# A change to a kernel

A Trainium2 kernel in raw Bass. Each change is traced through the code before it is run; then its result is given, and at the end why.

## The inputs

From the reference program:

~~~python
D_MODEL = 1024
BATCH = 1
SEQ = 256
DEPTH = 2
POOL_WINDOWS = (2, 4, 8, 16)
POOL_WIDTH = 512
POOL_GROUP = POOL_WIDTH // len(POOL_WINDOWS)
N_HEADS = 8
HEAD_DIM = 64
ATTN_WIDTH = N_HEADS * HEAD_DIM
MOBA_BLOCK = 256
MOBA_TOP_K = 3
Q_CHUNK = 64
ROPE_THETA = 10000.0
N_BRANCH = 2
IN_WIDTH = POOL_WIDTH + 3 * ATTN_WIDTH + N_BRANCH * D_MODEL
D_FF = 2816
EPS = 1e-6
NEG = -1e30
GRID_W = 64
NA_HEADS = 8
NA_HEAD_DIM = 64
NA_WIN_ROWS = 8
NA_WIN_COLS = 16
NA_W = NA_HEADS * NA_HEAD_DIM
RET_HEADS = 4
RET_QK_DIM = 128
RET_V_DIM = 256
RET_CHUNK = 128
RET_QK_W = RET_HEADS * RET_QK_DIM
RET_V_W = RET_HEADS * RET_V_DIM
ROPE_BASE = 10000.0
IN_SIZES = (NA_W, NA_W, NA_W, RET_QK_W, RET_QK_W, RET_V_W, RET_V_W, D_MODEL, D_MODEL)
IN_SPLITS = tuple(int(s) for s in np.cumsum(IN_SIZES)[:-1])
D_IN = int(sum(IN_SIZES))
CONV_W = 3
PLE_DIM = 256
LN_EPS = 1e-5
GN_EPS = 1e-6
DEEPNORM_ALPHA = (2.0 * DEPTH) ** 0.25
DEEPNORM_BETA = (8.0 * DEPTH) ** -0.25
def setup_inputs(seed=0):
    out = dict(first_inputs(seed))
    for name, value in second_inputs(seed + 1).items():
        if name != "x":
            out[name + "_2"] = value
    return out
def setup_inputs(seed=0):
    import zlib
    import numpy as np
    out = dict(_drawn_inputs(seed))
    spreads = {}
    factors = {'q_norm': 4.513,
     'k_norm': 4.336,
     'na_rpb_2': 59.161,
     'ret_decay_f_2': 24.512,
     'ret_decay_b_2': 24.624,
     'w_branch_a_2': 2.713,
     'conv_b_2': 8.0}
    for name, (base, spread) in spreads.items():
        noise = np.random.default_rng([zlib.crc32(name.encode()), seed]).standard_normal(out[name].shape)
        drawn = base * np.exp(spread * noise) if base else spread * noise
        out[name] = __import__('jax').numpy.asarray(drawn.astype(out[name].dtype))
    for name, factor in factors.items():
        out[name] = (out[name] * factor).astype(out[name].dtype)
    return out
~~~

## The kernel

This version passes the check below. Parts that the changes do not touch are left out, as marked.

~~~python
from contextlib import ExitStack
import numpy as np
import concourse.bass as bass
from concourse import mybir
F32 = mybir.dt.float32
F32R = mybir.dt.float32r
ACT = mybir.ActivationFunctionType
ALU = mybir.AluOpType
P = 128
T = 256
D = 1024
DT = D // P
TT = T // P
# ... lines 14 to 16 left out
HEADS, HEAD_DIM = 8, 64
HALVES = HEADS // 2
WINDOWS = (2, 4, 8, 16)
POOL_EDGE = max(WINDOWS)
RET_HEADS, RET_QK, RET_V = 4, 128, 256
GRID_W, NA_ROWS, NA_COLS = 64, 8, 16
# ... lines 23 to 32 left out
SLOTS = 3
CHUNK = 2048
# ... lines 35 to 58 left out
    def __init__(self, sem, hybrid, second=0, setup=0, between=0):
        self.sem = sem
        self.per = (hybrid, second)
        self.before = (setup, setup + DEPTH * hybrid + between)
# ... lines 63 to 65 left out
    def at(self, signal, n):
        return self.layer * signal.per[self.kind] + (signal.before[self.kind] + n)
    def uses(self, c, turn=0):
        return self.layer * USES[self.kind] + (self.kind * DEPTH * USES[0] + c // SLOTS) + turn
def ffn_walk(eng, c0, step):
    for n, (kind, i) in enumerate((("A", 0), ("B", 0), ("A", 1), ("B", 1), ("D", 0))):
        step(kind, i, c0 + n, 0)
    with eng.Fori(0, PAIRS - 3) as turn:
        for n, (kind, lag) in enumerate((("A", 0), ("B", 0), ("D", 1))):
            step(kind, turn + (2 - lag), c0 + 5 + n, turn)
    for n, (kind, lag) in enumerate((("A", 0), ("B", 0), ("D", 1))):
        step(kind, PAIRS - 1 - lag, c0 + FFN_CHUNKS - 4 + n, 0)
    step("D", PAIRS - 1, c0 + FFN_CHUNKS - 1, 0)
def hybrid_and_neighbourhood_kernel(nc, xT, stream, cols1, cols2, pool_w, pT, rpb, consts, out):
    ctx = ExitStack()
    with ctx:
# ... lines 82 to 85 left out
        def signal(name, hybrid, second=0, setup=0, between=0):
            return Signal(sem(name), hybrid, second, setup, between)
        raw = sb("raw", [P, SLOTS, CHUNK])
        w_hi = sb("w_hi", [P, SLOTS, CHUNK], F32R)
        w_lo = sb("w_lo", [P, SLOTS, CHUNK], F32R)
# ... lines 91 to 96 left out
        br_hi, br_lo = br_parts[:, 0, :, :], br_parts[:, 1, :, :]
# ... lines 98 to 109 left out
        rs = sb("rs", [P, TT])
# ... lines 111 to 131 left out
        v_tok = area1
# ... lines 133 to 146 left out
        ret_v = area3[:, :, :].rearrange("p f t -> p (f t)").rearrange("p (a n) -> p a n", a=TT)
        ret_turn = ret_v[:, :, 3 * T:4 * T]
# ... lines 149 to 156 left out
        banks = [ctx.enter_context(nc.psum_tensor(f"bank{b}", [P, 2, T], F32)) for b in range(4)]
        gate_two = ctx.enter_context(nc.psum_tensor("gate_two", [P, 2, 2, T], F32))
# ... lines 159 to 163 left out
        def flat(ap):
            return ap.rearrange("p a t -> p (a t)")
        def piece(j):
            return slice(j * CHUNK // HALVES, (j + 1) * CHUNK // HALVES)
        def by_piece(last, s, pieces):
            return [pieces] * (HALVES - 1) + [last[s]]
        front, rear = slice(0, CHUNK // 2), slice(CHUNK // 2, CHUNK)
# ... lines 171 to 179 left out
        earlier = konst[:, K_DIST + TT * T:K_DIST + 2 * TT * T]
# ... lines 181 to 205 left out
        rs_ready = signal("rs_ready", 3)
# ... lines 207 to 217 left out
        up_mid = signal("up_mid", 0, PAIRS)
        up_left = signal("up_left", 0, PAIRS)
        up_taps = signal("up_taps", 0, PAIRS)
        prod_ready = signal("prod_ready", 2 * PAIRS, PAIRS)
        hid_hi_ready = signal("hid_hi_ready", 2 * PAIRS, PAIRS)
        hid_ready = signal("hid_ready", 2 * PAIRS, PAIRS)
# ... lines 224 to 229 stand in the diff
        qk_var_ready = signal("qk_var_ready", 4)
        qk_rs_ready = signal("qk_rs_ready", 4)
        k_cols_ready = signal("k_cols_ready", 2)
        k_spread = signal("k_spread", 2)
        k_normed = signal("k_normed", 2)
        qk_turned = [signal(f"qk_turned{b}", *(2 * 16 * P // half for half in TURN)) for b in range(2)]
        qk_sin = signal("qk_sin", 4, 4)
        qk_cos = signal("qk_cos", 4, 4)
        qk_ready = signal("qk_ready", 4, 4)
# ... lines 239 to 309 left out
        def _(sp):
# ... lines 311 to 327 left out
            for j in range(HALVES):
# ... lines 329 to 332 left out
                sp.dma_start(out[:, j * 2 * T:(j + 1) * 2 * T], flat(x[:, 2 * j:2 * j + 2, :])).then_inc(out_done, 16)
            sp.wait_ge(out_done, HALVES * 16)
        @block.gpsimd
        def _(pool):
# ... lines 337 to 350 left out
            def norm(here, n):
                pool.wait_ge(ms_ready.sem, here.at(ms_ready, n + 1))
                power(rs[:, :], ms[:, :]).then_inc(rs_ready.sem, 1)
# ... lines 354 to 356 left out
            def layer_norm(here, n):
                first_sum(here, n)
                pool.wait_ge(ln_var.sem, here.at(ln_var, n + 1))
                power(rs[:, :], ms[:, :]).then_inc(ln_rs.sem, 1)
            for layer in range(DEPTH):
# ... lines 362 to 383 left out
                for b in range(2):
                    first = sums[b][:, b:4:2, 0:POOL_EDGE]
                    pool.tensor_tensor(first, first, edge[:, b:4:2, :], ALU.mult).then_inc(pool_step.sem, 1)
# ... lines 387 to 395 left out
            def load_tables(l, n):
                pool.dma_start(area4[:, :], rpb[bass.ds(l, 1)].rearrange("a p n -> (a p) n")).then_inc(bias_in, 16)
                pool.dma_start(flat(ple_in[:, :, :]), pT[bass.ds(l, 1)].rearrange("a p n -> (a p) n")
# ... lines 399 to 401 left out
                rows = area4[:, :].rearrange("p (m c) -> p m c", c=GRID_W)
                for r in range(0, HEADS * ROW_STEPS, MASK_ROWS):
                    some = rows[:, r:r + MASK_ROWS, :]
# ... lines 405 to 441 left out
        def _(act):
            def split_hi(s, uses):
                act.wait_ge(raw_full[s], (uses + 1) * 16)
                act.activation(w_hi[:, s, :], raw[:, s, :], ACT.Copy).then_inc(hi_ready[s], 1)
            def split_hi_part(s, cols, uses):
                act.wait_ge(raw_full[s], (uses + 1) * 16)
                return act.activation(w_hi[:, s, cols], raw[:, s, cols], ACT.Copy)
# ... lines 449 to 455 left out
            def norm_input(here, n, gains, pairs):
                if n == 0:
                    act.wait_ge(col1_in, 16)
                for j in pairs:
                    act.wait_ge(x_ready.sem, here.at(x_ready, HALVES * (n - 1) + j + 1))
                    for k in (2 * j, 2 * j + 1):
                        act.activation(br_hi[:, k, :], x[:, k, :], ACT.Copy, scale=gains[:, k:k + 1]).then_inc(xg_hi.sem, 1)
                    if n:
                        squares(n, j)
            def norm_mean(here, n):
                act.wait_ge(ss_ready.sem, here.at(ss_ready, n + 1))
                if n == 1:
                    act.activation(floor[:, :], means[n][:, 0:TT], ACT.Identity, bias=floor0, scale=HEAD_DIM * EPS
                                   ).then_inc(floor_set.sem, 1)
                    act.wait_ge(floor_set.sem, here.at(floor_set, 1))
                    act.activation(k_floor[:, :], floor[:, :], ACT.Copy, scale=1.0 / HEAD_DIM)
                act.activation(ms[:, :], means[n][:, 0:TT], ACT.Identity, bias=eps6).then_inc(ms_ready.sem, 1)
            def lower_half(out, pair):
                return act.activation(out, pair[:, :, 1, :], ACT.Copy)
            def hidden_upper(here, n, place=hid_hi):
                act.wait_ge(prod_ready.sem, here.at(prod_ready, n + 1))
                act.activation(place[:, 0:2, :], hidden, ACT.Copy).then_inc(hid_hi_ready.sem, 1)
            def ffn(here, c0, f):
# ... lines 479 to 482 left out
                def step(kind, i, c, turn):
# ... lines 484 to 499 left out
                    if kind == "D" and c < final - 1:
# ... lines 501 to 504 left out
            def softmax_exp(here, h, keys, scale):
                act.wait_ge(nmax_ready.sem, here.at(nmax_ready, h + 1))
                b = h % 2
                for a in range(TT):
                    part = soft[:, b, a, 0:keys[a]]
                    e = act.activation(part, part, ACT.Exp, bias=stat[:, b, 2 + a:3 + a], scale=scale(a),
                                       accum_out=stat[:, b, 4 + a:5 + a])
                e.then_inc(exp_ready.sem, 1)
            def turn_halves(here, n, two):
                half, place = TURN[here.kind], turned_places[here.kind][n % 2]
                if n >= 2:
                    act.wait_ge(qk_ready.sem, here.at(qk_ready, n - 1))
# ... lines 517 to 519 left out
            def weights_out(here, h, keys):
# ... lines 521 to 524 left out
                act.activation(flat(softT[:, h % 2, :, :])[:, 0:n], flat(banks[6][:, :, :])[:, 0:n], ACT.Copy
                               ).then_inc(pT_ready.sem, 1)
            def attention_out(here, j):
                act.wait_ge(pv_done.sem, here.at(pv_done, 2 * j + 2))
                act.activation(att_hi[:, j, :], banks[7][:, j % 2, :], ACT.Copy).then_inc(att_hi_ready.sem, 1)
            def merged_upper(here, merged, upper, j):
                act.wait_ge(merged_ready.sem, here.at(merged_ready, j + 1))
                act.activation(upper[:, 2 * j:2 * j + 2, :], merged[:, 2 * j:2 * j + 2, :], ACT.Copy
                               ).then_inc(merged_hi.sem, 1)
            def split_hi_piece(s, j):
                act.wait_ge((piece_full[s] + [raw_full[s]])[j], 16)
                act.activation(w_hi[:, s, piece(j)], raw[:, s, piece(j)], ACT.Copy
                               ).then_inc(by_piece(hi_ready, s, piece_hi[s])[j], 1)
            for j in range(HALVES):
                act.dma_start(flat(x[:, 2 * j:2 * j + 2, :]), xT[:, j * 2 * T:(j + 1) * 2 * T]).then_inc(x_in[j], 16)
# ... lines 540 to 547 left out
                squares(0, j)
            for layer in range(DEPTH):
                here = Place(0, layer)
                cur = col1[:, layer, :]
                split_hi(2, here.uses(2))
                ffn(here, 0, 0)
                norm_input(here, 1, cur[:, C_MIX:C_MIX + DT], range(HALVES))
# ... lines 555 to 560 stand in the diff
                        col = C_Q if m < 2 else C_K
                        act.activation(qk[:, 2 * m:2 * m + 2, :], bank[:, :, :], ACT.Copy, scale=cur[:, col:col + 1]
                                       ).then_inc(mix_evac.sem, 1)
# ... lines 564 to 576 stand in the diff
                        turn_halves(here, p, qk[:, 2 * p:2 * p + 2, :])
                    if m == 0:
                        split_after(here, c)
                    if m == 1:
                        norm_mean(here, 1)
                    if 1 <= m < 5:
                        p = m - 1
                        act.wait_ge(qk_ms.sem, here.at(qk_ms, m))
                        for a in range(TT):
                            at = a * 2 * HEADS + 4 * p
                            least, scale = (floor[:, a:a + 1], float(HEAD_DIM)) if p < 2 else (k_floor[:, a:a + 1], 1.0)
                            e = act.activation(qk_var[:, a, 4 * p:4 * p + 4], banks[0][:, 0, at:at + 4], ACT.Identity,
                                               bias=least, scale=scale)
                        e.then_inc(qk_var_ready.sem, 1)
                    if m == 10:
                        act.wait_ge(pool_y.sem, here.at(pool_y, 1))
                        for g in range(4):
                            act.activation(in_hi[:, g, :], banks[g // 2][:, g % 2, :], ACT.Copy,
                                           scale=cur[:, C_SCALE + g:C_SCALE + g + 1]).then_inc(pool_hi.sem, 1)
# ... lines 596 to 619 left out
                    if m in (3, 4):
# ... lines 621 to 624 left out
                        act.activation(k_cols[:, :, :].rearrange("p a (h d) -> p a h d", d=HEAD_DIM),
                                       qk_rs[:, :, 4 * p:4 * p + 4].unsqueeze(3).broadcast_to([P, TT, 4, HEAD_DIM]), ACT.Copy
# ... lines 627 to 635 left out
            act.activation(steps[1], steps[0], ACT.Exp, scale=-1.0).then_inc(decay_scal, 1)
            act.wait_ge(decay_scal, 2)
            act.activation(steps[2], steps[1], ACT.Ln, bias=1.0).then_inc(decay_scal, 1)
            for layer in range(DEPTH):
# ... lines 640 to 645 left out
                def shifted_upper(n, col_b):
                    for k in range(DT):
                        act.wait_ge(ln_scaled.sem, here.at(ln_scaled, DT * n + k + 1))
                        act.activation(br_hi[:, k, :], work[:, k, :], ACT.Identity,
# ... lines 650 to 656 left out
                    if n == 1:
                        act.wait_ge(x_new.sem, here.at(x_new, DT))
                    for j in pairs:
                        act.wait_ge(c_ready.sem, here.at(c_ready, HALVES * n + j + 1))
                        act.activation(work[:, 2 * j:2 * j + 2, :], x[:, 2 * j:2 * j + 2, :], ACT.Square
                                       ).then_inc(c_sq.sem, 1)
# ... lines 663 to 669 stand in the diff
                    bank = banks[4 + m % 2 if m < 38 else m % 2]
                    if m < 4:
# ... lines 672 to 679 stand in the diff
                        if m == 6:
                            act.wait_ge(dist_ready.sem, here.at(dist_ready, RET_HEADS))
# ... lines 682 to 691 stand in the diff
                        act.activation(silu_g[:, 2 * (m - 14):2 * (m - 13), :], bank[:, :, :], ACT.Silu
                                       ).then_inc(mix_evac.sem, 1)
                    elif m < 22 or 24 <= m < 28:
                        j = m - 18 if m < 22 else m - 24
                        if m == 24:
                            act.wait_ge(branch_evac.sem, here.at(branch_evac, 2))
                        act.activation(gates2[:, 2 * j:2 * j + 2, :], bank[:, :, :], ACT.Sigmoid).then_inc(mix_evac.sem, 1)
                    elif m >= 38:
# ... lines 700 to 702 left out
                        act.activation(ple_gate[:, j % 2, :], flat(bank[:, :, :]), ACT.Sigmoid).then_inc(mix_evac.sem, 1)
# ... lines 704 to 713 left out
                    if 0 <= m - 18 < RET_HEADS:
# ... lines 715 to 717 left out
                        act.activation(in_hi[:, 2 * h:2 * h + 2, :], silu_g[:, 2 * h:2 * h + 2, :], ACT.Copy
                                       ).then_inc(ret_hi.sem, 1)
                    if m == 24:
                        act.wait_ge(ple_in_sem, (layer + 1) * 16)
                        act.activation(ple_hi[:, :, :], ple_in[:, :, :], ACT.Copy).then_inc(ple_split_hi.sem, 1)
                    if 28 <= m < 31:
                        split_after(here, m)
                        merged_upper(here, merged2, br_hi, m - 28)
                    elif m == 31:
                        merged_upper(here, merged2, br_hi, m - 28)
# ... lines 728 to 749 left out
                def step(kind, i, c, turn):
# ... lines 751 to 753 left out
                    if kind == "A":
                        lower_half(up_gate, gate_two).then_inc(gate_part.sem, 1)
                        act.wait_ge(gate_sum.sem, here.at(gate_sum, i + 1))
                        for a in range(2):
                            mid = cur[:, bass.ds(i * 2 + (C_TAP + FT + a), 1)]
                            add = cur[:, bass.ds(i * 2 + (C_CONVB + a), 1)]
                            e = act.activation(glu_a[:, a, :], up_gate[:, a, :], ACT.Identity, bias=add, scale=mid)
                        e.then_inc(gate_act.sem, 1)
                    if kind == "B":
# ... lines 763 to 770 left out
                        for a in range(2):
                            mid = cur[:, bass.ds(i * 2 + (C_TAP + FT + FT // 2 + a), 1)]
                            add = cur[:, bass.ds(i * 2 + (C_CONVB + FT // 2 + a), 1)]
                            e = act.activation(glu_b[:, a, :], whole[:, a, :], ACT.Identity, bias=add, scale=mid)
# ... lines 775 to 783 left out
                    if kind == "D" and c < CHUNKS[1] - 2:
# ... lines 785 to 800 left out
            for k in range(DT - 2):
                act.wait_ge(last_scaled, k // 2 + 1)
                act.activation(x[:, k, :], work[:, k, :], ACT.Identity, bias=cur[:, C_B2 + k:C_B2 + k + 1],
                               scale=cur[:, C_G2 + k:C_G2 + k + 1]).then_inc(x_new.sem, 1)
        @block.vector
        def _(dve):
            def split_lo(s, uses):
                dve.wait_ge(hi_ready[s], uses + 1)
                dve.tensor_tensor(w_lo[:, s, :], raw[:, s, :], w_hi[:, s, :].bitcast(F32), ALU.subtract
                                  ).then_inc(lo_ready[s], 1)
            def split_lo_part(s, cols):
                return dve.tensor_tensor(w_lo[:, s, cols], raw[:, s, cols], w_hi[:, s, cols].bitcast(F32), ALU.subtract)
# ... lines 813 to 818 left out
            def xg_lower(here, n, gains, pairs):
                for k in range(2 * pairs[0], 2 * pairs[-1] + 2):
                    dve.wait_ge(xg_hi.sem, here.at(xg_hi, DT * (n - 1) + k + 1))
                    dve.scalar_tensor_tensor(out=br_lo[:, k, :], in0=x[:, k, :], scalar=gains[:, k:k + 1],
                                             in1=br_hi[:, k, :].bitcast(F32), op0=ALU.mult, op1=ALU.subtract
                                             ).then_inc(xg_ready.sem, 1)
            def sum_squares(here, n):
                first = squares_of[n][:, 0:2, :]
                for j in range(1, HALVES):
# ... lines 828 to 830 left out
                    dve.tensor_tensor(first, first, squares_of[n][:, 2 * j:2 * j + 2, :], ALU.add).then_inc(sq_sum.sem, 1)
# ... lines 832 to 845 left out
            def ffn(here, c0, f, n_next, next_gains):
# ... lines 847 to 853 left out
                def product(i):
                    dve.wait_ge(up_scaled.sem, here.at(up_scaled, i + (f * PAIRS + 1)))
                    dve.wait_ge(gate_act.sem, here.at(gate_act, i + (f * PAIRS + 1)))
                    dve.tensor_tensor(hidden, glu_a, glu_b, ALU.mult).then_inc(prod_ready.sem, 1)
                def step(kind, i, c, turn):
# ... lines 859 to 861 left out
                    if c == c0 + 2:
# ... lines 863 to 865 left out
                        product(0)
# ... lines 867 to 874 left out
                    if kind == "B":
                        dve.wait_ge(up_part.sem, here.at(up_part, i + (f * PAIRS + 1)))
                        add_upper(glu_b, up_two).then_inc(up_sum.sem, 1)
                        if c != c0 + 1:
                            scaled_up(i)
                            dve.wait_ge(hid_ready.sem, here.at(hid_ready, i + f * PAIRS))
                            product(i)
                    if c == final - 2:
                        hidden_lower(here, f * PAIRS + PAIRS - 1, att_hi, att_lo)
                    if kind == "D" and c < final - 1:
# ... lines 885 to 901 left out
            def softmax_scores(here, h, keys, added, scale=None):
# ... lines 903 to 913 left out
                if scale is None:
                    e = dve.tensor_scalar(low, top, -1.0, None, ALU.mult)
                else:
                    e = dve.scalar_tensor_tensor(out=low, in0=top, scalar=-1.0, in1=scale, op0=ALU.mult, op1=ALU.mult)
                e.then_inc(nmax_ready.sem, 1)
            def softmax_weights(here, h, keys):
# ... lines 920 to 923 left out
                for a in range(TT):
                    part = soft[:, b, a, 0:keys[a]]
                    e = dve.tensor_scalar(part, part, stat[:, b, 6 + a:7 + a], None, ALU.mult)
# ... lines 927 to 930 left out
            def turn_pairs(here, n, two, cos, sin):
# ... lines 932 to 938 left out
                dve.tensor_tensor(two, two, turned, ALU.add).then_inc(qk_ready.sem, 1)
# ... lines 940 to 942 left out
            def split_lo_piece(s, j):
                dve.wait_ge(*((piece_hi[s], j + 1) if j < HALVES - 1 else (hi_ready[s], 1)))
                dve.tensor_tensor(w_lo[:, s, piece(j)], raw[:, s, piece(j)], w_hi[:, s, piece(j)].bitcast(F32), ALU.subtract
# ... lines 946 to 953 left out
            for layer in range(DEPTH):
# ... lines 955 to 957 left out
                for m in range(MIX1):
# ... lines 959 to 976 left out
                    if 3 <= m < 7:
# ... lines 978 to 980 left out
                        if p >= 2:
                            dve.wait_ge(qk_ready.sem, here.at(qk_ready, p + 1))
# ... lines 983 to 991 left out
                    if m in (16, 17):
                        if m == 16:
                            dve.wait_ge(sig_ready.sem, here.at(sig_ready, 1))
                        for a in range(2):
                            f = 4 * (m - 16) + 2 * a
                            part = merged1[:, f:f + 2, :]
                            e = dve.tensor_tensor(part, part, banks[f // 2][:, :, :], ALU.mult)
# ... lines 999 to 1003 left out
                    if m == 18:
                        dve.wait_ge(sig_ready.sem, here.at(sig_ready, 2))
                        dve.wait_ge(branch_evac.sem, here.at(branch_evac, 2))
                        for j in range(HALVES):
# ... lines 1008 to 1012 left out
                            part = gates1[1][:, f:f + 2, :]
                            dve.tensor_tensor(part, part, banks[(4, 5, 2, 3)[j]][:, :, :], ALU.mult
                                              ).then_inc(part_ready.sem, 1)
                            dve.wait_ge(part_ready.sem, here.at(part_ready, j + 1))
                            dve.tensor_tensor(merged1[:, f:f + 2, :], merged1[:, f:f + 2, :], part, ALU.add
# ... lines 1018 to 1042 left out
            for layer in range(DEPTH):
# ... lines 1044 to 1073 left out
                def square_sums(n, pairs):
                    first = work[:, 0:2, :]
                    for j in pairs:
# ... lines 1077 to 1079 left out
                        dve.tensor_tensor(first, first, work[:, 2 * j:2 * j + 2, :], ALU.add).then_inc(csq_sum.sem, 1)
# ... lines 1081 to 1097 left out
                def layer_norm(n, col, col_b):
                    def shifted_lower(k):
                        dve.wait_ge(xs_hi.sem, here.at(xs_hi, DT * n + k + 1))
                        dve.scalar_tensor_tensor(out=br_lo[:, k, :], in0=work[:, k, :],
                                                 scalar=cur[:, col_b + k:col_b + k + 1],
                                                 in1=br_hi[:, k, :].bitcast(F32), op0=ALU.add, op1=ALU.subtract
# ... lines 1104 to 1115 left out
                for m in range(MIX2):
# ... lines 1117 to 1126 left out
                    if 0 <= m - 15 < RET_HEADS:
# ... lines 1128 to 1132 left out
                        dve.scalar_tensor_tensor(out=flat(softT[:, h % 2, :, :]), in0=flat(banks[2 + h % 2][:, :, :]),
# ... lines 1134 to 1161 left out
                    if m in (22, 23):
                        for a in range(2):
                            f = 4 * (m - 22) + 2 * a
                            if a == 0:
                                dve.wait_ge(mix_evac.sem, here.at(mix_evac, 22))
# ... lines 1167 to 1169 left out
                    if 28 <= m < 32:
                        j = m - 28
                        f = 2 * j
                        part = gates2[:, f:f + 2, :]
                        dve.wait_ge(mix_evac.sem, here.at(mix_evac, 26))
                        dve.tensor_tensor(part, part, banks[j % 2][:, :, :], ALU.mult).then_inc(branch_evac.sem, 1)
                        dve.wait_ge(branch_evac.sem, here.at(branch_evac, 3 + j))
                        dve.tensor_tensor(merged2[:, f:f + 2, :], merged2[:, f:f + 2, :], part, ALU.add
                                          ).then_inc(merged_ready.sem, 1)
                        if j >= 1:
                            merged_lower(here, j - 1, merged2, br_hi, br_lo)
                        if j == HALVES - 1:
                            merged_lower(here, j, merged2, br_hi, br_lo)
# ... lines 1183 to 1197 left out
                    if m >= 38:
                        j = m - 38
                        two = ple_out[:, 2 * j:2 * j + 2, :]
                        dve.wait_ge(mix_evac.sem, here.at(mix_evac, 27 + j))
                        dve.tensor_tensor(flat(two), flat(banks[(4, 5, 2, 3)[j]][:, :, :]), ple_gate[:, j % 2, :], ALU.mult
# ... lines 1203 to 1231 left out
                def taps(out, bank, i, first, left, done, n):
                    for a in range(2):
                        w = cur[:, bass.ds(i * 2 + (first + a), 1)]
                        e = dve.scalar_tensor_tensor(out=out[:, a, 1:T], in0=bank[:, a, 0:T - 1], scalar=w,
                                                     in1=out[:, a, 1:T], op0=ALU.mult, op1=ALU.add)
                    e.then_inc(left.sem, 1)
                    dve.wait_ge(left.sem, here.at(left, n))
                    for a in range(2):
                        w = cur[:, bass.ds(i * 2 + (first + 2 * FT + a), 1)]
                        e = dve.scalar_tensor_tensor(out=out[:, a, 0:T - 1], in0=bank[:, a, 1:T], scalar=w,
                                                     in1=out[:, a, 0:T - 1], op0=ALU.mult, op1=ALU.add)
                    e.then_inc(done.sem, 1)
                def step(kind, i, c, turn):
# ... lines 1245 to 1272 left out
                    if kind == "D" and c < CHUNKS[1] - 2:
# ... lines 1274 to 1303 left out
        def _(pe):
            def take(here, c, turn=0):
                pe.wait_ge(lo_ready[c % SLOTS], here.uses(c, turn) + 1)
            def product(out, whi, wlo, xhi, xlo, start, stop):
                pe.matmul(out, whi, xlo, start=start, stop=False, skip_group_check=True)
                pe.matmul(out, wlo, xhi, start=False, stop=False, skip_group_check=True)
                return pe.matmul(out, whi, xhi, start=False, stop=stop, skip_group_check=True)
            def upper_first(c, outs, upper_there, lower_there):
                s, width = c % SLOTS, len(outs) * P
                for k in range(DT):
                    upper_there(k)
                    for f, out in enumerate(outs):
                        at = k * width + f * P
                        pe.matmul(out, w_lo[:, s, at:at + P], br_hi[:, k, :], start=k == 0 and f % 2 == 0, stop=False,
                                  skip_group_check=True)
                        pe.matmul(out, w_hi[:, s, at:at + P], br_hi[:, k, :], start=False, stop=False,
                                  skip_group_check=True)
                    lower_there(k)
                    for f, out in enumerate(outs):
                        at = k * width + f * P
                        e = pe.matmul(out, w_hi[:, s, at:at + P], br_lo[:, k, :], start=False, stop=k == DT - 1,
                                      skip_group_check=True)
                e.then_inc(w_used[s], 1)
            def features(c, outs, hi, lo, tiles, k_first=None, fresh=True, stop=True, tile_done=None):
                s, width = c % SLOTS, len(outs) * P
                def one(f, k):
                    at = k * width + f * P
                    return product(outs[f], w_hi[:, s, at:at + P], w_lo[:, s, at:at + P], hi[:, k, :], lo[:, k, :],
# ... lines 1332 to 1344 left out
            def halves(c, pair, parts, k_first=lambda k: None):
                s = c % SLOTS
                for k in range(DT):
                    k_first(k)
                    for f in range(2):
                        at = k * 2 * P + f * P
                        pe.matmul(pair[:, f, :, :], w_hi[:, s, at:at + P], parts[:, :, k, :], start=k == 0, stop=False,
                                  skip_group_check=True)
                        e = pe.matmul(pair[:, f, 0, :], w_lo[:, s, at:at + P], parts[:, 0, k, :], start=False,
                                      stop=k == DT - 1, skip_group_check=True)
                return e.then_inc(w_used[s], 1)
# ... lines 1356 to 1368 stand in the diff
                    pe.wait_ge(matrices_in, 16)
                pe.wait_ge(sq_sum.sem, here.at(sq_sum, (HALVES - 1) * (n + 1)))
                for a in range(TT):
                    for f in range(2):
                        e = pe.matmul(means[n][:, a:a + 1], squares_of[n][:, f, a * P:(a + 1) * P], mean_of[:, 0:1],
                                      start=f == 0, stop=f == 1, skip_group_check=True)
                e.then_inc(ss_ready.sem, 1)
            def spread(out, cols):
                for a in range(TT):
                    e = pe.matmul(out[:, a * P:(a + 1) * P], cols(a), ident, start=True, stop=True, skip_group_check=True)
                return e
            def spread_factor(out):
                return spread(out, lambda a: rs[:, a:a + 1].broadcast_to([P, P]))
# ... lines 1382 to 1385 left out
            def ffn_final(here, c, f):
                s = c % SLOTS
                for t in range(DT) if here.kind == 0 else (0, 2, 1, 3, 4, 5, 6, 7):
                    for k in range(2):
                        at = k * D + t * P
                        e = product(acc[t], w_hi[:, s, at:at + P], w_lo[:, s, at:at + P], att_hi[:, k, :],
# ... lines 1392 to 1399 left out
            def ffn(here, c0, f, start, parts):
                def step(kind, i, c, turn):
                    if not (here.kind == 0 and here.layer == 0 and f == 0 and c in (0, 1)):
                        take(here, c, turn)
                    if kind == "D":
# ... lines 1405 to 1411 left out
                    elif not (c0 <= c < c0 + 3 and start(c)):
# ... lines 1413 to 1416 left out
                        if here.kind == 1 and c == c0 + FFN_CHUNKS - 3:
                            features(c, two(banks[6]), br_hi, br_lo, DT)
# ... lines 1419 to 1421 left out
            def scores(here, j, keys):
                if j >= 1:
                    pe.wait_ge(max_ready.sem, here.at(max_ready, 2 * j))
                for a in range(TT):
                    for half in range(2):
                        rows = slice(HEAD_DIM * half, HEAD_DIM * (half + 1))
                        e = pe.matmul(banks[2 + half][:, a, 0:keys[a]], qk[rows, j, a * P:(a + 1) * P],
                                      qk[rows, HALVES + j, 0:keys[a]], start=True, stop=True, skip_group_check=True)
                        if a == TT - 1:
                            e.then_inc(scored.sem, 1)
            def turn_weights(here, h, keys):
# ... lines 1433 to 1435 left out
                turned = flat(banks[6][:, :, :])
# ... lines 1437 to 1443 left out
            def weigh_values(here, j, keys):
# ... lines 1445 to 1448 left out
                for k in range(TT):
                    n = P * sum(k * P < keys[a] for a in range(TT))
                    for half in range(2):
                        rows = slice(HEAD_DIM * half, HEAD_DIM * (half + 1))
                        h = 2 * j + half
                        e = pe.matmul(banks[7][rows, j % 2, T - n:T], v_tok[:, k, h * HEAD_DIM:(h + 1) * HEAD_DIM],
                                      flat(softT[:, half, :, :])[:, at:at + n], start=k == 0, stop=k == TT - 1,
# ... lines 1456 to 1462 left out
            for layer in range(DEPTH):
# ... lines 1464 to 1468 left out
                def norm_start(n, c0):
                    def spread_at(k):
                        if k == 5:
                            pe.wait_ge(rs_ready.sem, here.at(rs_ready, n + 1))
# ... lines 1473 to 1480 left out
                    def start(c):
# ... lines 1482 to 1484 left out
                        if n == 1:
                            features(c, two(banks[4 + (c - c0) % 2]), br_hi, br_lo, DT, k_first=k_first)
# ... lines 1487 to 1498 left out
                for m in range(MIX1):
                    c = FFN_CHUNKS + m
                    bank = banks[4 + m % 2]
                    take(here, c)
                    if 2 <= m < 8:
                        pe.wait_ge(mix_evac.sem, here.at(mix_evac, m - 1))
# ... lines 1505 to 1507 left out
                        pe.wait_ge(pool_ready.sem, here.at(pool_ready, 1))
                    elif m == 18:
                        pe.wait_ge(mix_scaled.sem, here.at(mix_scaled, 10))
                        pe.wait_ge(att_ready.sem, here.at(att_ready, HALVES))
                    elif m == 19:
                        pe.wait_ge(branch_evac.sem, here.at(branch_evac, 2))
# ... lines 1514 to 1520 stand in the diff
                        hi, lo = (in_hi, in_lo) if m < 18 else (att_hi, att_lo)
                        features(c, outs, hi, lo, HALVES, tile_done=second_half if m == 19 else None)
                    elif m == 20:
                        features(c, two(banks[m - 20]), in_hi, in_lo, DT, k_first=lambda k: pe.wait_ge(
                            merged_lo.sem, here.at(merged_lo, k // 2 + 1)))
                    elif m > 20:
                        features(c, two(banks[m - 20]), in_hi, in_lo, DT)
                    else:
                        features(c, two(bank), br_hi, br_lo, DT)
                    if 1 <= m < 5:
                        p = m - 1
                        pe.wait_ge(qk_sq_ready.sem, here.at(qk_sq_ready, p + 1))
# ... lines 1533 to 1561 left out
            for layer in range(DEPTH):
# ... lines 1563 to 1602 left out
                for m in range(MIX2):
                    bank = banks[4 + m % 2 if m < 38 else m % 2]
                    take(here, m)
                    if 2 <= m < 22:
                        pe.wait_ge(mix_evac.sem, here.at(mix_evac, m - 1))
                    elif m == 22:
                        pe.wait_ge(ret_o.sem, here.at(ret_o, RET_HEADS))
                    elif m in (24, 25):
                        pe.wait_ge(mix_evac.sem, here.at(mix_evac, m - 3))
# ... lines 1612 to 1614 left out
                    elif m in (26, 27):
                        pe.wait_ge(mix_evac.sem, here.at(mix_evac, m - 3))
                    elif m in (30, 31, 32):
                        pe.wait_ge(branch_evac.sem, here.at(branch_evac, m - 27))
                    elif m == 36:
                        pe.wait_ge(mix_evac.sem, here.at(mix_evac, 26))
                        pe.wait_ge(ple_split.sem, here.at(ple_split, 1))
                    elif m in (40, 41):
                        pe.wait_ge(mix_evac.sem, here.at(mix_evac, m - 13))
# ... lines 1624 to 1630 stand in the diff
                            pe.wait_ge(att_ready.sem, here.at(att_ready, HALVES))
                        features(m, two(banks[at]) + two(banks[at + 1]), att_hi, att_lo, HALVES)
                    elif 28 <= m < 32:
                        features(m, two(banks[m % 2]), in_hi, in_lo, DT)
                    elif 32 <= m < 36:
                        features(m, two(banks[m - 32]), br_hi, br_lo, DT, k_first=None if m > 32 else lambda k: pe.wait_ge(
# ... lines 1637 to 1646 left out
                    elif m == 38:
                        upper_first(m, two(bank), there(0, xg_hi, xs_hi), there(0, xg_ready, xs_ready))
                    else:
                        features(m, two(bank), br_hi, br_lo, DT)
# ... lines 1651 to 1654 left out
                    if m % 2 == 1 and 0 <= (m - 5) // 2 < HALVES:
                        pe.wait_ge(mix_evac.sem, here.at(mix_evac, 4))
                        scores(here, (m - 5) // 2, ALL_KEYS)
                    if 0 <= m - 15 < RET_HEADS:
                        h = m - 15
                        pe.wait_ge(qk_ready.sem, here.at(qk_ready, 4))
# ... lines 1661 to 1666 left out
                    if 0 <= m - 16 < RET_HEADS:
# ... lines 1668 to 1671 left out
                        for a in range(TT):
                            for k in range(TT):
                                e = pe.matmul(banks[h % 2][:, a, :], softT[:, h % 2, k, a * P:(a + 1) * P],
                                              ret_v[:, k, h * RET_V:(h + 1) * RET_V], start=k == 0, stop=k == TT - 1,
# ... lines 1676 to 1697 left out
def _constants():
# ... lines 1699 to 1701 left out
    k[:, K_MEAN:K_MEAN + P] = 1.0 / D
# ... lines 1703 to 1729 left out
def _tile(w, rows, cols):
    part = w[rows, cols]
    return part.reshape(-1, P, part.shape[1]).transpose(1, 0, 2).reshape(P, -1)
def _ffn_chunks(up, down):
    whole = slice(None)
    def piece(kind, i):
        if kind == "D":
            return _tile(down, slice(i * T, (i + 1) * T), whole)
        at = i * T + (D_FF if kind == "B" else 0)
        return _tile(up, whole, slice(at, at + T))
    order = [("A", 0), ("B", 0)]
    for i in range(1, PAIRS):
        order += [("A", i), ("B", i), ("D", i - 1)]
# ... lines 1743 to 1761 stand in the diff
        for i in range(2):
            half = np.zeros((P, CHUNK), np.float32)
            half[:, :CHUNK // 2] = _tile(a["w_ple_proj_2"][l], slice(None), slice(i * wide, (i + 1) * wide))
            chunks.append(half)
        chunks += _columns(a["w_ple_gate_2"][l], 4)
        chunks += _ffn_chunks(a["w_up_2"][l], a["w_down_2"][l])
    out = np.empty((STREAM, P, CHUNK), np.float32)
    for n, c in enumerate(chunks):
        out[n] = c
    assert len(chunks) == STREAM
# ... lines 1772 to 1774 left out
def kernel(**inputs):
# ... lines 1776 to 1791 left out
    arrays = {
        "xT": _tile(a["x"][0].T, slice(None), slice(None)),
# ... lines 1794 to 1797 left out
        "pT": np.stack([_tile(a["p_2"][l, 0].T, slice(None), slice(None)) for l in range(DEPTH)]),
# ... lines 1799 to 1808 left out
    return np.ascontiguousarray(got.reshape(P, DT, T).transpose(2, 1, 0).reshape(1, T, D))
~~~

## The check

Each version is built for the chip and then run in the instruction-level simulator with its race detector on. The run must end, and the outputs must be finite and agree with the reference within bounds. A version can fail by a data race, a semaphore race, a deadlock, NaN or inf, wrong values, a read of memory that it has not written, or a refusal by the build. The simulator fills memory that was never written with NaN and refuses most reads of bytes that still belong to an earlier tile.

## Change 1, to the kernel above

~~~diff
--- before.py
+++ after.py
@@ -224,6 +224,7 @@
         acc_done = signal("acc_done", 2 * (HALVES - 1), HALVES - 1)
         mix_evac = signal("mix_evac", 6, 30)
         mix_scaled = signal("mix_scaled", 10)
+        wide_half = signal("wide_half", 1, 3)
         branch_evac = signal("branch_evac", 2, 6)
         qk_sq_ready = signal("qk_sq_ready", 4)
         qk_ms = signal("qk_ms", 4)
@@ -555,6 +556,11 @@
                 split_hi(2, here.uses(FFN_CHUNKS + 2))
                 for m in range(MIX1):
                     c = FFN_CHUNKS + m
+                    if m == 5:
+                        act.wait_ge(rs_ready.sem, here.at(rs_ready, 2))
+                        act.wait_ge(wide_half.sem, here.at(wide_half, 1))
+                        act.activation(v_tok[:, 0, :], flat(banks[4][:, :, :]), ACT.Copy, scale=rs[:, 0:1]
+                                       ).then_inc(mix_evac.sem, 1)
                     chunk_done(here, c)
                     bank = banks[4 + m % 2]
                     if m < 4:
@@ -564,13 +570,9 @@
                         if m >= 2:
                             act.wait_ge(qk_ms.sem, here.at(qk_ms, m - 1))
                         act.activation(qk_sq[:, m % 2, :], flat(bank[:, :, :]), ACT.Square).then_inc(qk_sq_ready.sem, 1)
-                    elif m < 6:
-                        if m == 4:
-                            act.wait_ge(rs_ready.sem, here.at(rs_ready, 2))
-                        for a in range(TT):
-                            e = act.activation(v_tok[:, a, (m - 4) * T:(m - 3) * T], bank[:, a, :], ACT.Copy,
-                                               scale=rs[:, a:a + 1])
-                        e.then_inc(mix_evac.sem, 1)
+                    elif m == 5:
+                        act.activation(v_tok[:, 1, :], flat(banks[5][:, :, :]), ACT.Copy, scale=rs[:, 1:2]
+                                       ).then_inc(mix_evac.sem, 1)
                     if m in (1, 2, 4, 5):
                         p = m - 1 if m < 3 else m - 2
                         act.wait_ge(mix_evac.sem, here.at(mix_evac, p + 1))
@@ -663,7 +665,16 @@
                 def offset_square(n):
                     act.wait_ge(offset_ready.sem, here.at(offset_ready, n + 1))
                     act.activation(offset_sq[:, :], banks[6][:, 1, :], ACT.Square).then_inc(offset_squared.sem, 1)
+                def wide_out(a, g):
+                    out = v_tok[:, a, :] if g == 0 else ret_v[:, a, (g - 1) * 2 * T:g * 2 * T]
+                    act.activation(out, flat(banks[4 + a][:, :, :]), ACT.Copy).then_inc(mix_evac.sem, 1)
                 for m in range(MIX2):
+                    if m in (5, 11, 13):
+                        if m == 13:
+                            act.wait_ge(qk_ready.sem, here.at(qk_ready, 4))
+                        g = (0, 1, 2)[(5, 11, 13).index(m)]
+                        act.wait_ge(wide_half.sem, here.at(wide_half, g + 1))
+                        wide_out(0, g)
                     chunk_done(here, m)
                     if m == 0 and layer:
                         act.wait_ge(x_new.sem, here.at(x_new, 0))
@@ -672,8 +683,8 @@
                         act.activation(qk[:, 2 * m:2 * m + 2, :], bank[:, :, :], ACT.Copy,
                                        scale=HEAD_DIM ** -0.5 if m < 2 else 1.0).then_inc(mix_evac.sem, 1)
                     elif m < 6:
-                        act.activation(v_tok[:, :, (m - 4) * T:(m - 3) * T], bank[:, :, :], ACT.Copy
-                                       ).then_inc(mix_evac.sem, 1)
+                        if m == 5:
+                            wide_out(1, 0)
                     elif m < 10:
                         two = ret_qk[:, 2 * (m - 6):2 * (m - 5), :]
                         act.activation(two, bank[:, :, :], ACT.Copy).then_inc(mix_evac.sem, 1)
@@ -682,10 +693,8 @@
                         act.wait_ge(mix_evac.sem, here.at(mix_evac, m + 1))
                         turn_halves(here, m - 6, two)
                     elif m < 14:
-                        if m == 13:
-                            act.wait_ge(qk_ready.sem, here.at(qk_ready, 4))
-                        act.activation(ret_v[:, :, (m - 10) * T:(m - 9) * T], bank[:, :, :], ACT.Copy
-                                       ).then_inc(mix_evac.sem, 1)
+                        if m in (11, 13):
+                            wide_out(1, m // 2 - 4)
                     elif m < 18:
                         if m == 14:
                             act.wait_ge(max_ready.sem, here.at(max_ready, HEADS))
@@ -1356,13 +1365,18 @@
             def two(bank):
                 return [bank[:, a, :] for a in range(2)]
             acc = [banks[f // 2][:, f % 2, :] for f in range(DT)]
-            def tokens(c, bank, hi, lo):
+            def wide_tokens(here, c, part, evacuated):
                 s = c % SLOTS
                 for a in range(TT):
-                    for k in range(DT):
-                        rows, cols = slice(a * P, (a + 1) * P), slice(k * T, (k + 1) * T)
-                        e = product(bank[:, a, :], hi[:, k, rows], lo[:, k, rows], w_hi[:, s, cols], w_lo[:, s, cols],
-                                    start=a == 0 and k == 0, stop=k == DT - 1)
+                    rows = slice(a * P, (a + 1) * P)
+                    if part == 0 and a == 1:
+                        pe.wait_ge(mix_evac.sem, here.at(mix_evac, evacuated))
+                    for k in range(DT // 2):
+                        cols, t = slice(k * 2 * T, (k + 1) * 2 * T), part * DT // 2 + k
+                        e = product(flat(banks[4 + a][:, :, :]), br_hi[:, t, rows], br_lo[:, t, rows], w_hi[:, s, cols],
+                                    w_lo[:, s, cols], start=part == 0 and k == 0, stop=part == 1 and k == DT // 2 - 1)
+                    if part == 1 and a == 0:
+                        e.then_inc(wide_half.sem, 1)
                 return e.then_inc(w_used[s], 1)
             def square_mean(here, n):
                 if n == 0 and here.layer == 0:
@@ -1514,7 +1528,7 @@
                     if m < 3:
                         norm_start(1, FFN_CHUNKS)(c)
                     elif m in (4, 5):
-                        tokens(c, bank, br_hi, br_lo)
+                        wide_tokens(here, c, m - 4, 4)
                     elif 16 <= m < 20:
                         at = (0, 2, 4, 2)[m - 16]
                         outs = two(banks[at]) + two(banks[at + 1])
@@ -1624,7 +1638,7 @@
                     if m == 0:
                         upper_first(m, two(bank), there(-1, xg_hi, xs_hi), there(-1, xg_ready, xs_ready))
                     elif m in (4, 5) or 10 <= m < 14:
-                        tokens(m, bank, br_hi, br_lo)
+                        wide_tokens(here, m, m % 2, m)
                     elif m in (22, 23):
                         at = 2 * (m - 22)
                         if m == 22:
@@ -1743,19 +1757,22 @@
     return [piece(*o) for o in order + [("D", PAIRS - 1)]]
 def _columns(w, n, first=0):
     return [_tile(w, slice(None), slice(first + i * T, first + (i + 1) * T)) for i in range(n)]
+def _wide(w, first):
+    return [_tile(w, slice(i * D // 2, (i + 1) * D // 2), slice(first, first + 2 * T)) for i in range(2)]
 def _stream(a):
     chunks = []
     for l in range(DEPTH):
         w, wide = a["w_in"][l], 4 * P
         chunks += _ffn_chunks(a["ffn1_w_gate_up"][l], a["ffn1_w_down"][l])
-        chunks += _columns(w, 6, 512) + _columns(w, 2) + _columns(w, 8, 2048)
+        chunks += _columns(w, 4, 512) + _wide(w, 1536) + _columns(w, 2) + _columns(w, 8, 2048)
         chunks += [_tile(a["w_branch_pool"][l], slice(None), slice(i * wide, (i + 1) * wide)) for i in range(2)]
         chunks += [_tile(a["w_branch_attn"][l], slice(None), slice(i * wide, (i + 1) * wide)) for i in range(2)]
         chunks += _columns(a["w_out"][l], 4)
         chunks += _ffn_chunks(a["ffn2_w_gate_up"][l], a["ffn2_w_down"][l])
     for l in range(DEPTH):
         w = a["w_in_2"][l]
-        chunks += _columns(w, 22)
+        chunks += _columns(w, 4) + _wide(w, 4 * T) + _columns(w, 4, 6 * T) + _wide(w, 10 * T) + _wide(w, 12 * T)
+        chunks += _columns(w, 8, 14 * T)
         chunks += [_tile(a["w_branch_a_2"][l], slice(None), slice(i * wide, (i + 1) * wide)) for i in range(2)]
         chunks += _columns(w, 4, 22 * T)
         chunks += _columns(a["w_branch_b_2"][l], 4) + _columns(a["w_out_2"][l], 4)
~~~

### Trace

1. The hunks in order.
 - Signals: adds `wide_half`, 1 per hybrid layer and 3 per second-kind layer.
 - ACT, hybrid: the `v_tok` evacuation moves to a block at the top of m=5 (bank 4, `rs[:, 0:1]`) and a branch after `chunk_done` (bank 5, `rs[:, 1:2]`).
 - ACT, second: `wide_out` evacuates banks 4 and 5 at m = 5, 11, 13 into `v_tok` or `ret_v`.
 - PE: `tokens` becomes `wide_tokens`, with each bank holding one token tile by 512 columns, accumulated over two chunks.
 - PE calls: hybrid `(m - 4, 4)`, second `(m % 2, m)`.
 - Host: `_wide` row-half chunks, and reordered streams.

2. Host layout. `_wide` gives rows i*512..(i+1)*512 and 512 columns. `_tile` makes that 4 k-tiles of 512 columns, 2048 in all, which equals CHUNK. The kernel reads `cols = k*512..(k+1)*512` for k = 0..3, with activation tile `t = part*4 + k`: 0..3, then 4..7. Counts: hybrid 4+2+2+8 = 16, which is what 6+2+8 was. Columns 1536..2047 are the former slices 4 and 5 of the range starting at 512. Second: 4+2+4+2+2+8 = 22, with starts 4T, 6T, 10T, 12T, 14T. The data agree.

3. Operand shapes. `flat(banks[4 + a])` is [128, 512] fp32, 2048 bytes, one bank, which the Trainium skill's PSUM page allows for one matmul output. lhsT is 128 token columns and the moving operand is 512 wide. `start` is set once per bank, at part 0, k=0, on the first matmul of `product`. Part 1 adds, so no second clear hits the open group. Each bank has one group, and the arithmetic closes.

4. Second kernel, counts on `mix_evac`. m=4: the existing wait is 3 (m=2 left bank 4), and before a=1 the new wait is 4 (m=3 left bank 5). ACT skips m=4 and increments twice at m=5, giving 5 and 6. m=6 waits 5 and m=7 waits 6: banks 4 and 5 in that order. m=10 waits 9, then 10 before bank 5; m=11 waits 10; ACT gives 11 and 12; m=12 waits 11, then 12; m=13 waits 12; ACT gives 13 and 14; m=14 and m=15 wait 13 and 14. In this kernel the printed m<4 branch reads each bank in one Copy only, and that Copy carries the increment. These bank reuses are ordered.

5. Second kernel, destinations. g=1 writes `ret_v` columns 0..511 and g=2 writes 512..1023. `ret_turn` is 768..1023, so g=2 must come after the turns. `wait_ge(qk_ready, 4)` stands before `wide_out(0, 2)` in the m=13 block. The index `m // 2 - 4` gives 1 for 11 and 2 for 13. Closed.

6. Could ACT at m=5 deadlock? It waits for `wide_half` before `chunk_done(m)`. PE raises it in part 1 after a=0, having needed chunk m. A slot ring of 3 with `split_hi(2, uses(FFN_CHUNKS + 2))` before the loop and `split_after` at m=0 implies that chunk m=5 is split around ACT's m=2, earlier than this wait. PE needs nothing from ACT's m=5 body to finish part 1. No cycle shows. `wide_half` reaches 1 per hybrid layer and 1, 2, 3 per second layer, matching the declaration.

7. Hybrid, bank 4 at m=4. PE has `wait_ge(mix_evac, m - 1)`, which is 3. The printed m<4 body on ACT is
 `act.activation(qk[...], bank[:, :, :], ACT.Copy, ...).then_inc(mix_evac.sem, 1)`, then
 `if m >= 2: act.wait_ge(qk_ms.sem, ... m - 1)`, then
 `act.activation(qk_sq[:, m % 2, :], flat(bank[:, :, :]), ACT.Square).then_inc(qk_sq_ready.sem, 1)`.
 The bank is thus read a second time after `mix_evac` has been raised. What protects that second read? PE's `if 1 <= m < 5: p = m - 1; pe.wait_ge(qk_sq_ready.sem, ... p + 1)`, placed after the projection of m. For bank 4, PE at the end of m=3 waits 3, which covers the Square of m=2. Bank 4 is safe for m=4.

8. Hybrid, bank 5. The Square of m=3 reads bank 5 and raises `qk_sq_ready` to 4. PE waits for 4 only at the end of m=4, p=3. Before the change bank 5 was next written at m=5, after that wait. Now `wide_tokens(here, c, 0, 4)` writes `banks[5]` with a=1 inside m=4. Its only added wait is `mix_evac >= 4`, met by the Copy of m=3, with the Square still to come.

9. Does another edge cover it? At the end of m=3 PE waits for `qk_sq_ready` 3, the Square of m=2. `take` for m=4 waits on `lo_ready`, reached through the ACT split of a chunk whose slot was freed by m=1. By the ring of step 6 that split belongs around ACT's m=1, earlier than its m=3 Square. The body of `chunk_done` is left out, but the printed ring gives no later edge. The Square's own wait is `qk_ms` 2, raised after m=2, so it does not place the Square relative to m=4 either. The twelve bank-4 matmuls that precede a=1 take time, but they give no semaphore order against ACT.

10. Result of that pair: PE writes with `start` over all 512 columns of bank 5 and ACT reads the same 512 columns, unordered. The skill's PSUM page says TensorE writing while ScalarE reads one bank and quadrant is a collision, and asks for a semaphore guard by bank. If the write lands first, `qk_sq` takes wrong squares. The passing schedule used `qk_sq_ready` as the guard, and the move bypasses it.

11. Remaining hybrid places. `v_tok` evacuations follow `rs_ready` 2 and `wide_half` 1. The bank 5 evacuation follows `chunk_done` of m=5. Increments are 5 and 6; PE's m=6 and m=7 wait 5 and 6. `p + 1` in `if m in (1, 2, 4, 5)` reaches at most 4, so skipping the m=4 increment starves nothing. These close.

12. Weighing: layout, counts and progress hold. The one fault is bank 5 in the hybrid layers, where the Square of m=3 and the part 0, a=1 matmuls of m=4 have no ordering edge. It arises in the first layer. Timing may keep the two apart and the values right, but a detector that follows semaphores should report it. The forecast is a data race on PSUM bank 5.

Verdict before the run: it fails with a data race (chance of passing: 6 in 100).

### Result

The version failed with a data race.

~~~text
PsumBankConflict: PSUM bank conflict (core 0): PE WRITE(gate_two) and the earlier Activation READ(gate_two) both use PSUM bank 5, partitions 0-31, and nothing orders them: the earlier instruction is Activation instruction #142 and engine PE is only synchronized with Activation instructions through #141.
Prior Instruction I-521 : ACT Activation wait:S[qk_ms]>=2 out=[dt.float32@area3_set+512:[[2048, 128], [1, 512]]] in=[dt.float32@gate_two_set+512:[[1024, 128], [1, 512]], 0, 1, 0] func=ActivationFunctionType.Square  update:S[qk_sq_ready]++1
Current Instruction I-5528 :  PE Matmult wait:S[mix_evac]>=4 out=[dt.float32@gate_two_set+512:[[1024, 128], [1, 512]]] in=[dt.float32r@w_lo_set+2048:[[6144, 128], [1, 512]], dt.float32r@br_parts_set+128:[[4096, 128], [1, 128]]] start_tensor_calc=True stop_tensor_calc=False tile_size=(128, 128) tile_position=(0, 0) 
~~~

## Trying a fix

Steps 7 to 10 found this fault. Activation #142 is the m=3 Square, with `qk_ms` >= 2; the PE Matmult waiting `mix_evac` >= 4 is part 0, a=1, ordered only through #141. A repair can supply `qk_sq_ready` 4 before bank 5's first matmul, in hybrid layers only.

~~~diff
--- before.py
+++ after.py
@@ -1372,4 +1372,6 @@
                     if part == 0 and a == 1:
                         pe.wait_ge(mix_evac.sem, here.at(mix_evac, evacuated))
+                        if here.kind == 0:
+                            pe.wait_ge(qk_sq_ready.sem, here.at(qk_sq_ready, 4))
                     for k in range(DT // 2):
                         cols, t = slice(k * 2 * T, (k + 1) * 2 * T), part * DT // 2 + k
~~~

The fourth increment of `qk_sq_ready` comes from the Square of m=3, so bank 5 has no reader left when a=1 starts. That Square needs PE's m=3 projection and `qk_ms` 2, raised after PE's m=2, both ahead of PE's m=4, so no cycle arises. The kind test matters because second-kind layers never raise this signal. PE's later wait for 4 stays valid. The remaining risk is a second fault at a left-out consumer of `v_tok` or of bank 5. Chance of passing: 85 in 100.

The patched version passed the check.

The run confirms that the wait for `qk_sq_ready` 4 supplies the missing order in the simulator, and that no second fault lay behind it; the patched version was not run on a chip. The patch cures the fault. It gives up only the overlap of the a=1 matmuls of m=4 with the Square of m=3. In hybrid layers the kept wait for `mix_evac` 4 adds nothing to it. No other printed place needs mending.

## Why change 1 failed

The deciding rule comes from the message and the Trainium skill's PSUM page alike: a TensorE write and a ScalarE read of one bank and quadrant need an order. Before the change PE next wrote bank 5 at m=5, behind its wait for `qk_sq_ready` 4 at the end of m=4. If the two overlap on a chip, the page gives a collision error and mostly wrong read data, so a chip is exposed to harm; not run.

The trace in hindsight. The forecast of a data race was right, and step 8 decided it. The recounts hold: twelve bank-4 matmuls before a=1, `qk_sq_ready` 3 at the end of m=3 and 4 at the end of m=4. Steps 6 and 9 rested on the slot ring with the bodies of `split_after` and `chunk_done` left out; "through #141" settles the doubt in step 9. The pass of the patched version, which keeps the layout and all other counts, supports steps 2 to 6 and 11 in the simulator.

To carry over. When a change makes PE write a PSUM bank earlier, list every earlier reader of that bank and check that some wait before the write orders it after the last read on each engine; a semaphore raised by the first of two reads does not cover the second.
